# A change to a kernel

A Trainium2 kernel in raw Bass. Each change is traced through the code before it is run; then its result is given, and at the end why.

## The inputs

From the reference program:

~~~python
D_MODEL = 1024
BATCH = 1
SEQ = 256
DEPTH = 2
GRID_W = 64
MEM_LEN = 256
HEAD_DIM = 64
DA_HEADS = 4
DA_VDIM = 2 * HEAD_DIM
DA_QK = DA_HEADS * 2 * HEAD_DIM
DA_V = DA_HEADS * DA_VDIM
Q_BLOCK = 128
NA_HEADS = 8
NA_W = NA_HEADS * HEAD_DIM
NA_WIN_ROWS = 8
NA_WIN_COLS = 16
NA_QCOLS = 16
NA_KCOLS = 32
SC_W = 512
SC_K = 3
N_BRANCH = 3
BRANCH_W = 512
IN_SPLITS = (DA_QK, DA_QK, DA_V, NA_W, NA_W, NA_W, SC_W, SC_W, SC_W, N_BRANCH * D_MODEL)
IN_COLS = 7680
XA_HEADS = 4
XA_DIM = D_MODEL // XA_HEADS
D_FF = 2816
FFN_K = 3
ROPE_THETA = 10000.0
LN_EPS = 1e-5
DEPTH_2 = 1
N_MEM = 256
MAX_POS_OFFSET = 1024
BLOCK = 128
RMS_EPS = 1e-6
NEG_INF = -1e30
MLA_HEADS = 8
MLA_NOPE = 64
MLA_ROPE = 32
MLA_V = 64
MLA_QK_DIM = MLA_NOPE + MLA_ROPE
MLA_Q_RANK = 384
MLA_KV_RANK = 256
MLA_WIDTH = MLA_HEADS * MLA_V
DIL_PAIRS = ((128, 1), (512, 4), (2048, 16))
DIL_GROUPS = 3
DIL_HEADS_PER_GROUP = 4
DIL_HEADS = DIL_GROUPS * DIL_HEADS_PER_GROUP
DIL_HEAD_DIM = 128
MEM_HEADS = 4
def setup_inputs(seed=0):
    out = dict(first_inputs(seed))
    for name, value in second_inputs(seed + 1).items():
        if name != "x":
            out[name + "_2"] = value
    return out
def setup_inputs(seed=0):
    import zlib
    import numpy as np
    out = dict(_drawn_inputs(seed))
    spreads = {}
    factors = {'lam_q1': 4.107,
     'lam_q2': 3.223,
     'lam_k2': 4.772,
     'subln_g': 8.0,
     'rpb': 23.43,
     'ffn_conv_b': 8.0,
     'mla_q_norm_2': 9.408,
     'g_mem_2': 3.516,
     'conv_b_2': 6.963,
     'mla_kv_norm_2': 2.877}
    for name, (base, spread) in spreads.items():
        noise = np.random.default_rng([zlib.crc32(name.encode()), seed]).standard_normal(out[name].shape)
        drawn = base * np.exp(spread * noise) if base else spread * noise
        out[name] = __import__('jax').numpy.asarray(drawn.astype(out[name].dtype))
    for name, factor in factors.items():
        out[name] = (out[name] * factor).astype(out[name].dtype)
    return out
~~~

## The kernel

This version passes the check below. Parts that the changes do not touch are left out, as marked.

~~~python
from contextlib import ExitStack
import numpy as np
import concourse.bass as bass
from concourse import mybir
F32 = mybir.dt.float32
F32R = mybir.dt.float32r
I32 = mybir.dt.int32
ACT = mybir.ActivationFunctionType
ALU = mybir.AluOpType
AX = mybir.AxisListType
P = 128
T = 256
# ... lines 13 to 19 left out
HALF_TILES = 4
# ... lines 21 to 35 left out
NJ = 6
def columns(*parts):
    at, n = {}, 0
    for name, width in parts:
        at[name] = n
# ... lines 41 to 49 stand in the diff
                       ("g_pre_ffn", DC), ("conv_w", 6 * FC), ("conv_b", 2 * FC))
COL_N = max(COL1_N, COL2_N)
SLOPES = np.exp2(-8.0 * np.arange(1, 13, dtype=np.float64) / 12).astype(np.float32).reshape(4, 3).T
COUNTS = {
# ... lines 54 to 72 left out
    "mem2_tile1_ready": (0, 0, 1, 0),
    "squares_done": (0, 0, 0, 18),
    "cT_hi_ready": (0, 0, 0, 3),
# ... lines 76 to 82 stand in the diff
    "x_tile0_ready": (1, 3, 3, 0),
    "x_ready": (1, 3, 3, 0),
    "lam_sums": (0, 1, 1, 0),
    "rope_ready": (0, 4, 4, 5),
# ... lines 87 to 106 left out
    "bias_built": (16, 16, 0, 0),
    "bias_in": (0, 1, 1, 0),
    "memT_saved": (0, 2, 0, 0),
# ... lines 110 to 115 stand in the diff
    "mem_rest_in": (1, 0, 0, 0),
    "x_in": (1, 0, 0, 0),
    "tables_in": (1, 0, 0, 0),
# ... lines 119 to 123 left out
        self.name, self.sem, self.unit, self.stage = name, sem, unit, stage
        self.counts = COUNTS.get(name, (0, 0, 0, 0))
    def at(self, n):
        return self.sem, self.unit * (self.stage.base(self) + n + 1)
    def last(self):
        return self.at(self.stage.said[self.name] - 1)
    def more(self):
        self.stage.count(self)
        return self.sem, self.unit
class Counter(Signal):
    def at(self, n):
        return self.sem, self.unit * (n + 1)
# ... lines 136 to 161 left out
def build(nc, a, out):
    stage = Stage()
    ctx = ExitStack()
    with ctx:
        def signal(name, unit=1):
            return Signal(name, ctx.enter_context(nc.semaphore(name)), unit, stage)
# ... lines 168 to 177 left out
        for name, width in sizes:
# ... lines 179 to 192 left out
        yT = sb("attn_outputs", 12 * T, "y")
# ... lines 194 to 196 left out
        const = sb("constants", CONST_N, "const")
# ... lines 198 to 207 left out
        def mat(tile, c0, n, w=T):
            return tile[:, c0:c0 + n * w].rearrange("p (c w) -> p c w", w=w)
# ... lines 210 to 220 left out
        ones = const[:, CONST["ones"]:CONST["ones"] + P]
        cos2 = const[:, CONST["cos"]:CONST["cos"] + 2 * T]
        sin2 = const[:, CONST["sin"]:CONST["sin"] + 2 * T]
        qa, ka = mat(area, 0, 4), mat(area, 4 * T, 4)
# ... lines 225 to 231 left out
        conv_tmp = mat(z_tok, 0, 4)
        ya_rms = mat(z_tok, 4 * T, 4)
        raw = mat(big, 0, 8)
        scratch = mat(e_ring, 2048, 2, 512)
        xq, xk = mat(area, 0, 8), mat(keep, 0, 8)
        xv = mat(area, 16 * T, 2, D)
        qm = mat(z_tok, 0, 8)
        km = mat(area, 0, 8)
        vm = mat(area, 8 * T, 2, 512)
        mk, mq = mat(keep, 0, 4), mat(area, 16 * T, 4)
        mv = mat(keep, 4 * T, 2, 512)
        dq, dk = mat(area, 24 * T, 12), mat(area, 36 * T, 12)
        dv = mat(area, 0, 2, 1536)
# ... lines 245 to 250 stand in the diff
        distm = z_tok[:, 0:2 * 512].rearrange("p (g w) -> p g w", g=2)
        merge_tmp = mat(z_tok, 0, 4, 512)
        blank = pT[:, 0:P]
        gain_tmp = mat(pT, 0, 4, 512)
        mem_tok = mat(area, 0, 2, D)
# ... lines 256 to 258 left out
        def cconst(name, i=0):
            return const[:, CONST[name] + i:CONST[name] + i + 1]
        ps = [ctx.enter_context(nc.psum_tensor(f"general{b}", [P, 512], F32)) for b in range(4)]
        sc = [ctx.enter_context(nc.psum_tensor(f"scores{b}", [P, 512], F32)) for b in range(2)]
        tp = ctx.enter_context(nc.psum_tensor("probs_transposed", [P, 512], F32))
        po = ctx.enter_context(nc.psum_tensor("attention_out", [P, 512], F32))
# ... lines 265 to 278 left out
        cT_hi = signal("cT_hi_ready")
# ... lines 280 to 288 left out
        full = [counter(f"general_full{b}") for b in range(5)]
# ... lines 290 to 299 left out
        dve_step = signal("dve_step")
# ... lines 301 to 311 left out
        rope_ready = signal("rope_ready")
# ... lines 313 to 320 left out
        lam_sum = signal("lam_sums")
        lam_exp = signal("lam_exp")
        angle_ready = signal("angle_ready")
# ... lines 324 to 329 stand in the diff
        mem2_factors = signal("mem2_factors")
        mem2_tile0 = signal("mem2_tile0_ready")
        mem2_tile1 = signal("mem2_tile1_ready")
# ... lines 333 to 338 left out
        FILLS, LAST_USE, AT, DOWN_HALF, GAINED = {}, {}, {}, {}, {}
# ... lines 340 to 365 left out
        def bank_of(key):
            return ps[fill_of(key)[0]]
        def when_full(key):
            b, n = fill_of(key)
            return full[b].at(n)
        def when_read(key, stage_name=None):
            b, n = fill_of(key, stage_name)
            return free[b].at(n)
        def read(key):
            return free[fill_of(key)[0]].more()
# ... lines 376 to 443 left out
        def _(pe):
            state = {"tile": 0, "bank": 0, "uses": [0] * 5}
            def open_bank(key, b=None):
                if b is None:
                    b = state["bank"] % 4
                    state["bank"] += 1
                n = state["uses"][b]
                state["uses"][b] += 1
                FILLS[(stage.name, key)] = (b, n)
                if n > 0:
                    pe.wait_ge(*free[b].at(n - 1))
                return b
# ... lines 456 to 551 left out
            def scores(j):
# ... lines 553 to 557 left out
                for g in range(parts_of(name)):
# ... lines 559 to 566 left out
                    dst = sc[n % 2]
# ... lines 568 to 753 left out
            def as_ready(name, stage_name=None):
                return lambda kc: pe.wait_ge(*when_read((name, kc // 2), stage_name)) if kc % 2 == 0 else None
# ... lines 756 to 767 left out
            def last_output_block():
                keys = (("wo", 3), ("wo", 4))
                g0 = state["tile"]
                for t, key in enumerate(keys):
# ... lines 772 to 779 left out
                    ins.then_inc(*full[b].more())
# ... lines 781 to 784 left out
            def ffn(source, spare):
                for i in range(FPAIR):
                    linear(("gt", i), XT, DC, True, before=as_ready(source) if i == 0 else None)
                    linear(("up", i), XT, DC, True)
                    if i == 1 and spare:
                        pe.wait_ge(*when_read(spare))
# ... lines 791 to 816 left out
            for l in range(DEPTH):
                stage.enter(("l0", "l1")[l])
                source = (("pro", "xT0"), ("l0", "ln2"))[l]
                for name in ("qa", "ka"):
                    for i in range(2):
                        linear((name, i), XT, DC, True, before=as_ready(source[1], source[0]) if (name, i) == ("qa", 0)
                               else None)
                for i in range(2):
# ... lines 825 to 836 stand in the diff
                if l == 1:
                    pe.wait_ge(*when_read(("xk", 3), "l0"))
                pe.wait_ge(*rope_ready.at(3))
                pe.wait_ge(*when_read(("va", 1)))
                held = attention("da", da_fillers)
                for key in (("qn", 0), ("qn", 1), ("kn", 0), ("kn", 1), ("vn", 0), ("vn", 1)):
                    pe.wait_ge(*when_read(key))
# ... lines 844 to 854 left out
                pe.wait_ge(*when_read(("xk", 3), "pro" if l == 0 else "l0"))
                pe.wait_ge(*when_read(("xq", 0)))
                pe.wait_ge(*when_read(("xv", 1)))
# ... lines 858 to 876 left out
                if l == 1:
                    for i in range(4):
                        pe.wait_ge(*when_read(("mem2T", i)))
# ... lines 880 to 897 left out
            for i in range(3):
                b = open_bank(("cT", i))
                for c in range(2):
                    lo, w = ((2 * i + c) * P, P) if 2 * i + c < 5 else (576, 96)
                    for t in range(2):
                        ins = nc.tensor.transpose(ps[b][0:w, c * T + t * P:c * T + t * P + P], cz[:, t, lo:lo + w],
                                                  ident)
                ins.then_inc(*full[b].more())
                AT[(stage.name, ("cT", i))] = state["tile"] // HALF_TILES
            filler(("gate", 6))
            for i in range(3):
                pe.wait_ge(*when_read(("cT", i)))
            for i in range(4):
                linear(("uq", i), XO, 3, True, m=96)
            for i in range(2):
                linear(("uk", i), [part[:, 3:5, :] for part in XO], 2, True)
# ... lines 914 to 928 stand in the diff
                filler(key)
            pe.wait_ge(*rope_ready.at(4))
            for key in (("uk", 0), ("uk", 1), ("uv", 0), ("uv", 1)):
                pe.wait_ge(*when_read(key))
# ... lines 933 to 936 left out
            for key in blocks("dq", 0, 6) + blocks("dk", 0, 5):
                pe.wait_ge(*when_read(key))
            held = attention("dil", dil_fillers)
            for key in (("mq", 0), ("mq", 1)):
                pe.wait_ge(*when_read(key))
# ... lines 942 to 960 left out
        def _(act):
            cursor = {"half": 0}
            def split_to(limit):
                for h in range(cursor["half"], limit):
# ... lines 965 to 968 left out
                cursor["half"] = max(cursor["half"], limit)
            def reach(key):
                split_to(split_limit(AT[(stage.name, key)]))
            def evacuate(key, dst, func=ACT.Copy, **kw):
                reach(key)
# ... lines 974 to 979 stand in the diff
                    reach((name, i))
                    act.wait_ge(*when_full((name, i)))
                    src = bank_of((name, i))
                    for c in range(2):
                        part, o = src[:, c * T:c * T + T], gain_tmp[:, i, c * T:c * T + T]
                        if bias is None:
                            ins = nc.scalar.activation(o, part, ACT.Copy, scale=gain(2 * i + c))
                        else:
                            ins = nc.scalar.activation(o, part, ACT.Identity, bias=bias(2 * i + c),
# ... lines 989 to 992 left out
            def gains_parts(name, gain, order=(natural, natural)):
                GAINED[(stage.name, name)] = stage.said.get(x_gained.name, 0)
                for k in range(DC):
                    if k >= 4:
                        split_to(AT[(stage.name, (name, k // 2))] + 2 * (k // 2) - 2)
                    act.wait_ge(*when_full((name, k // 2)))
# ... lines 999 to 1044 left out
            def attn_out(j):
# ... lines 1046 to 1050 left out
                if name in ("da", "dil"):
                    c = 8 + (i // 2 if name == "da" else i)
                    dst, src = yT3[:, c, :], po[:, 0:T]
                    if name == "dil":
                        dst, src = natural(dst), regrouped(src)
                    nc.scalar.activation(dst, src, ACT.Copy).then_inc(*po_read.more())
                else:
                    dst, src = out_place(name, i)
                    nc.scalar.activation(dst[0], src, ACT.Copy).then_inc(*out_hi.more())
            def filler(key):
                kind, i = key
                if kind == "gate":
                    reach(key)
                    act.wait_ge(*when_full(key))
                    src = bank_of(key)
                    if stage.kind == "layer":
                        if i == 0:
                            act.wait_ge(*(mt_saved.at(1) if stage.layer == 0 else mt_in.at(-1)))
                        nc.scalar.activation(big3[:, 2 * i:2 * i + 2, :],
                                             src[:, :].rearrange("p (c w) -> p c w", w=T), ACT.Tanh,
                                             scale=0.5).then_inc(*read(key))
                    else:
# ... lines 1073 to 1077 left out
                        ins.then_inc(*read(key))
                elif kind in ("gc", "gb", "kn", "xk", "xq", "mk", "mq", "dq", "dk"):
                    dst = {"gc": gc, "gb": gb, "kn": kn, "xk": xk, "xq": xq, "mk": mk, "mq": mq, "dq": dq,
                           "dk": dk}[kind]
                    evacuate(key, dst[:, 2 * i:2 * i + 2, :])
                elif kind in ("vn", "xv", "mv", "dv"):
                    dst = {"vn": vn, "xv": xv, "mv": mv, "dv": dv}[kind]
# ... lines 1085 to 1111 left out
            def ya_roots():
                for i in range(2):
                    reach(("ss", i))
                    act.wait_ge(*when_full(("ss", i)))
                    src = bank_of(("ss", i))
                    nc.scalar.activation(ya_rms[:, 2 * i:2 * i + 2, :],
                                         src[:, :].rearrange("p (c w) -> p c w", w=T), ACT.Sqrt,
                                         bias=cconst("eps_ln"), scale=1.0 / P).then_inc(*read(("ss", i)))
# ... lines 1120 to 1129 left out
            def ffn(gates_too, packed, w, b):
                def first_tap(i, k, which):
                    reach((which, i))
                    act.wait_ge(*when_full((which, i)))
# ... lines 1134 to 1143 left out
                for i in range(FPAIR + 1):
                    if i < FPAIR:
                        first_tap(i, 0, "gt")
                    if i >= 1:
                        act.wait_ge(*when_read(("gt", i - 1)))
# ... lines 1149 to 1155 left out
            for i in range(DC // 2):
                act.wait_ge(*when_full(("memT", i)))
                src = bank_of(("memT", i))
# ... lines 1159 to 1165 left out
            gains("xT0", lambda c: cconst("emb_g", c), lambda c: cconst("emb_b", c))
            filler(("xk", 3))
            for l in range(DEPTH):
# ... lines 1169 to 1174 stand in the diff
                    evacuate(("qn", i), qn[:, 2 * i:2 * i + 2, :])
                    if i == 0:
                        act.wait_ge(*lam_sum.at(0))
# ... lines 1178 to 1181 left out
                reach(("mix", 3))
# ... lines 1183 to 1209 left out
                if l == 0:
                    layer_norm(2)
                    split_to(AT[(stage.name, ("xk", 2))] + SPLIT - 2)
                    act.wait_ge(*when_full(("xk", 2)))
                    nc.scalar.activation(xk[:, 4:6, :], bank_of(("xk", 2))[:, :].rearrange("p (c w) -> p c w", w=T),
                                         ACT.Copy).then_inc(*read(("xk", 2)))
# ... lines 1216 to 1222 left out
            def mean_square(src, width, n0, first=None, both=None):
# ... lines 1224 to 1231 left out
                nc.scalar.activation(nst[:, n0 + 8:n0 + 10], nst[:, n0:n0 + 2], ACT.Sqrt,
                                         bias=cconst("eps_rms"), scale=1.0 / width).then_inc(*std_ready.more())
            def evacuate_only(key, dst):
                act.wait_ge(*when_full(key))
                nc.scalar.activation(dst, bank_of(key)[:, :].rearrange("p (c w) -> p c w", w=T),
                                     ACT.Copy).then_inc(*read(key))
# ... lines 1238 to 1246 left out
            for c in range(2):
                part = slice(c * 512, c * 512 + 512)
# ... lines 1249 to 1263 left out
            act.wait_ge(*when_read(("c", 2)))
# ... lines 1265 to 1272 left out
            for i in range(3):
                reach(("cT", i))
                act.wait_ge(*when_full(("cT", i)))
                src = bank_of(("cT", i))
                for c in range(2):
# ... lines 1278 to 1280 left out
                        ins = nc.scalar.activation(natural(XO[0][:, k, :]), regrouped(src[:, c * T:c * T + T]), ACT.Copy,
                                                   scale=g)
                    else:
# ... lines 1284 to 1289 stand in the diff
            nc.scalar.activation(sin2[64:96, T:2 * T], angle[64:96, :], ACT.Sin)
            nc.scalar.activation(half_sine[64:96, :], angle[64:96, :], ACT.Sin, scale=0.5).then_inc(*sin_ready.more())
            for i in range(4):
                reach(("uq", i))
                act.wait_ge(*when_full(("uq", i)))
# ... lines 1295 to 1300 stand in the diff
                src = bank_of(("uk", i))
                for par in range(2):
                    ins = nc.scalar.activation(km[0:64, 4 * i + par:4 * i + par + 3:2, :],
                                               src[64 * par:64 * par + 64, :].rearrange("p (c w) -> p c w", w=T),
                                               ACT.Copy)
                ins.then_inc(*read(("uk", i)))
# ... lines 1307 to 1313 left out
            for cb in range(3):
                reach(("wo", cb))
                act.wait_ge(*when_full(("wo", cb)))
# ... lines 1317 to 1322 left out
            def output_square(t):
                key = ("wo", 3 + t)
                reach(key)
                act.wait_ge(*when_full(key))
# ... lines 1327 to 1364 left out
        def _(dve):
# ... lines 1366 to 1374 left out
            def reach(key):
                split_to(split_limit(AT[(stage.name, key)]))
            def low(dst, src, hi):
                return nc.vector.tensor_tensor(dst, src, hi.bitcast(F32), ALU.subtract)
            def gains(name, dst, between=None, pairs=range(DC // 2)):
                for i in pairs:
# ... lines 1381 to 1386 left out
                    low(lo, src, hi).then_inc(*read((name, i)))
                    if between:
                        between(i)
            def gains_parts(name, gain, order=(natural, natural)):
                for k in range(DC):
# ... lines 1392 to 1399 left out
                    if k % 2:
                        ins.then_inc(*read((name, k // 2)))
# ... lines 1402 to 1419 left out
            def next_x(n, within=None):
                dve.wait_ge(*rows_in.at(n))
                for t in range(2):
# ... lines 1423 to 1428 left out
                    nc.vector.tensor_tensor(x3[:, t, :], x3[:, t, :], rows[:, D:2 * D],
                                            ALU.add).then_inc(*(x_tile0, x_ready)[t].more())
            def residual_norm(name, k, n, between=None):
                dve.wait_ge(*x_ready.at(k))
                for cb in range(4):
# ... lines 1434 to 1436 left out
                    dve.wait_ge(*when_full((name, cb)))
                    src = bank_of((name, cb))
                    at = slice(cb * T, cb * T + T)
                    nc.vector.scalar_tensor_tensor(z3[:, :, at], x3[:, :, at], ALPHA, halves(src),
                                                           ALU.mult, ALU.add).then_inc(*read((name, cb)))
                    dve.wait_ge(*when_read((name, cb)))
# ... lines 1443 to 1446 left out
            def residual_down(k):
                dve.wait_ge(*x_ready.at(k))
                for t in range(2):
                    for c in range(2):
                        at = slice(c * 512, c * 512 + 512)
                        dve.wait_ge(*down_full.at(2 * t + c))
                        nc.vector.scalar_tensor_tensor(z3[:, t, at], x3[:, t, at], ALPHA, down[2 * t + c][:, :],
                                                       ALU.mult, ALU.add).then_inc(*dve_step.more())
# ... lines 1455 to 1458 left out
            def last_norm():
# ... lines 1460 to 1471 left out
                nc.vector.scalar_tensor_tensor(x3[:, 0, :], z3[:, 0, :], nst[:, 54:55], rows[:, D:2 * D],
                                               ALU.mult, ALU.add).then_inc(*x_tile0.more())
# ... lines 1474 to 1477 left out
                split_to(DOWN_HALF[(stage.name, FPAIR - 1)] + SPLIT + 1)
                for c in range(2):
                    part = slice(c * 512, c * 512 + 512)
# ... lines 1481 to 1495 stand in the diff
                number = NUM[stage.kind][0]
                reach(("scores", j))
                if name in ("na", "mla", "dil"):
                    need_exp_buffer(dve, j)
                for g in range(parts_of(name)):
# ... lines 1501 to 1504 left out
                    if name == "na":
                        for t in range(2):
                            j0 = 2 * (1 - t)
                            ins = nc.vector.scalar_tensor_tensor(
                                e[:, t * T:t * T + T], src[:, t * T:t * T + T], SCALE[name],
                                bias_tab[:, i, j0:j0 + 4, :].rearrange("p j k -> p (j k)"), ALU.mult, ALU.add)
# ... lines 1511 to 1560 left out
            def filler(key):
                kind, i = key
                if kind == "hc":
                    dve.wait_ge(*when_read(("gc", i)))
                    dve.wait_ge(*when_full(key))
                    src = bank_of(key)
                    nc.vector.tensor_tensor(cin[:, 2 * i:2 * i + 2, :], gc[:, 2 * i:2 * i + 2, :], halves(src),
                                                    ALU.mult).then_inc(*read(key))
            def attn_out(j):
# ... lines 1570 to 1575 left out
                dst, src = out_place(name, i)
                low(dst[1], src, dst[0]).then_inc(*po_read.more())
# ... lines 1578 to 1591 left out
            def gated_conv(chunks):
                for c in chunks:
# ... lines 1594 to 1598 left out
                    src, dst = cin[:, c, :], conv_tmp[:, c, :]
# ... lines 1600 to 1632 left out
            def merge(order):
                for cb in range(4):
                    for n, br in enumerate(order):
# ... lines 1636 to 1642 left out
                        if n == 0:
                            nc.vector.scalar_tensor_tensor(acc, gate, 1.0, halves(src), ALU.add,
                                                           ALU.mult).then_inc(*read(key))
                            continue
                        nc.vector.scalar_tensor_tensor(tmp, gate, 1.0, halves(src), ALU.add,
                                                       ALU.mult).then_inc(*read(key))
                        dve.wait_ge(*when_read(key))
                        nc.vector.tensor_tensor(acc, acc, tmp, ALU.add).then_inc(*merge_step.more())
# ... lines 1651 to 1657 left out
            def ffn(gates_too, packed, w):
                def outer_taps(i, k, which):
# ... lines 1660 to 1676 left out
                    ins.then_inc(*read((which, i)))
                def product(i):
                    prod = sbuf(i)
                    dve.wait_ge(*silu_done.at(i))
                    if gates_too:
                        dve.wait_ge(*when_read(("up", i)))
                        nc.vector.tensor_tensor(prod, prod, cbuf(i % 2, 1), ALU.mult).then_inc(*dve_step.more())
                        dve.wait_ge(*dve_step.last())
                    else:
                        dve.wait_ge(*when_full(("up", i)))
                        src = bank_of(("up", i))
                        nc.vector.tensor_tensor(prod, prod, src[:, :], ALU.mult).then_inc(*read(("up", i)))
                        dve.wait_ge(*when_read(("up", i)))
# ... lines 1690 to 1712 left out
            for i in range(DC // 2):
                dve.wait_ge(*mem_hi.at(i))
                low(MT[1][:, 2 * i:2 * i + 2, :], halves(bank_of(("memT", i))),
                    MT[0][:, 2 * i:2 * i + 2, :]).then_inc(*read(("memT", i)))
# ... lines 1717 to 1725 left out
            reach(("xk", 3))
            next_x(0)
            for l in range(DEPTH):
# ... lines 1729 to 1735 left out
                dve.wait_ge(*dve_step.last())
                nc.vector.tensor_reduce(nst[:, 56:58], prod, AX.X, ALU.add).then_inc(*lam_sum.more())
                nc.vector.tensor_tensor(nst[:, 61:62], colp("subln"), colp("one_minus"), ALU.mult)
# ... lines 1739 to 1745 stand in the diff
                dve.wait_ge(*dve_step.last())
                nc.vector.tensor_tensor(nst[:, 60:61], nst[:, 62:63], colp("lam_init"),
                                        ALU.subtract).then_inc(*dve_step.more())
# ... lines 1749 to 1788 left out
            nc.vector.tensor_scalar(nst[:, 3:4], nst[:, 1:2], 1.0 / D, EPS_RMS, ALU.mult,
                                    ALU.add).then_inc(*sums_ready.more())
# ... lines 1791 to 1802 left out
            ang, trn, red = turns[64:96, :], half_sine[64:96, :], angle[64:96, :]
            nc.vector.tensor_copy(ang, pos_int[64:96, :]).then_inc(*dve_step.more())
            dve.wait_ge(*dve_step.last())
            nc.vector.tensor_scalar(ang, ang, const[64:96, CONST["inv"]:CONST["inv"] + 1], None,
                                    ALU.mult).then_inc(*dve_step.more())
            dve.wait_ge(*dve_step.last())
            nc.vector.tensor_scalar(trn, ang, 1.0 / (2 * np.pi), ROUND, ALU.mult, ALU.add).then_inc(*dve_step.more())
# ... lines 1810 to 1812 left out
            nc.vector.scalar_tensor_tensor(red, trn, -TWO_PI[0], ang, ALU.mult, ALU.add).then_inc(*dve_step.more())
            dve.wait_ge(*dve_step.last())
            nc.vector.scalar_tensor_tensor(red, trn, -TWO_PI[1], red, ALU.mult, ALU.add).then_inc(*dve_step.more())
            dve.wait_ge(*dve_step.last())
            nc.vector.scalar_tensor_tensor(red, trn, -TWO_PI[2], red, ALU.mult, ALU.add).then_inc(*dve_step.more())
# ... lines 1818 to 1826 left out
            for i in range(3):
                reach(("cT", i))
                dve.wait_ge(*cT_hi.at(i))
# ... lines 1830 to 1835 left out
                ins.then_inc(*read(("cT", i)))
# ... lines 1837 to 1840 left out
            for c in range(2):
                ins = nc.vector.tensor_scalar(cos2[64:96, c * T:c * T + T], turns[64:96, :], -2.0, 1.0,
                                              ALU.mult, ALU.add)
            ins.then_inc(*dve_step.more())
# ... lines 1845 to 1870 stand in the diff
            dve.wait_ge(*dil_in.at(0))
            attention("dil", dil_fillers)
            attention("mem", mem_fillers, {1: ya_split})
            merge((0, 1, 2))
            dve.wait_ge(*rows_in.at(0))
            for cb in range(3):
                at = slice(cb * T, cb * T + T)
                reach(("wo", cb))
                dve.wait_ge(*squares_done.at(WO_SQUARES + cb))
                nc.vector.tensor_tensor(z3[:, :, at], halves(bank_of(("wo", cb))),
                                        rows[:, at].unsqueeze(1).to_broadcast([P, 2, T]),
                                        ALU.mult).then_inc(*read(("wo", cb)))
            reach(("wo", 3))
            nc.vector.tensor_reduce(nst[:, 72:74], block_sums[:, :, 0:3], AX.X, ALU.add).then_inc(*dve_step.more())
            dve.wait_ge(*dve_step.last())
            nc.vector.tensor_scalar(nst[:, 72:74], nst[:, 72:74], 1.0 / D, EPS_RMS, ALU.mult,
                                    ALU.add).then_inc(*sums_ready.more())
            def output_sum(t):
                at = slice(3 * T, 4 * T)
                dve.wait_ge(*squares_done.at(WO_SQUARES + (3, 5)[t]))
                nc.vector.tensor_tensor(z3[:, t, at], bank_of(("wo", 3 + t))[:, 0:T], rows[:, at],
                                        ALU.mult).then_inc(*read(("wo", 3 + t)))
# ... lines 1893 to 1895 left out
                dve.wait_ge(*when_read(("wo", 3 + t)))
                for c in range(2):
                    part = slice(c * 512, c * 512 + 512)
                    nc.vector.scalar_tensor_tensor(x3[:, t, part], z3[:, t, part], nst[:, 16 + t:17 + t],
                                                   x3[:, t, part], ALU.mult, ALU.add).then_inc(*sum_ready.more())
            def first_half_mean(t):
                dve.wait_ge(*squares_done.at(WO_SQUARES + (4, 7)[t]))
                nc.vector.tensor_scalar(nst[:, 74 + t:75 + t], nst[:, 76 + 2 * t:77 + 2 * t], 1.0 / D, EPS_RMS, ALU.mult,
                                        ALU.add).then_inc(*sums_ready.more())
# ... lines 1905 to 1908 left out
            for cb in range(3):
                dve.wait_ge(*when_read(("wo", cb)))
# ... lines 1911 to 1917 left out
            for c in range(2):
                part = slice(c * 512, c * 512 + 512)
                nc.vector.tensor_scalar(z3[:, 1, part], x3[:, 1, part], nst[:, 19:20], None, ALU.mult).then_inc(*xhat1.more())
# ... lines 1921 to 1924 left out
            for t in range(2):
                for c in range(2):
                    part = slice(c * 512, c * 512 + 512)
# ... lines 1928 to 1931 left out
                    if c == 0:
                        nc.vector.tensor_scalar(nst[:, 84 + t:85 + t], nst[:, 80 + 2 * t:81 + 2 * t], 1.0 / D, EPS_RMS,
                                                ALU.mult, ALU.add).then_inc(*sums_ready.more())
# ... lines 1935 to 1937 left out
                for c in range(2):
                    part = slice(c * 512, c * 512 + 512)
                    nc.vector.scalar_tensor_tensor(x3[:, t, part], z3[:, t, part], nst[:, 20 + t:21 + t],
                                                   x3[:, t, part], ALU.mult, ALU.add).then_inc(*out_ready.more())
        @block.gpsimd
        def _(pool):
# ... lines 1944 to 1948 left out
            def build_bias(l):
                for h in range(RPB_H):
                    for s in range(2):
# ... lines 1952 to 1954 left out
                        dst = a["bias_scratch"][l, 64 * s:64 * s + 64, h * NJ * 64:(h + 1) * NJ * 64]
                        pool.dma_start(dst.rearrange("p (j k) -> j p k", j=NJ), src).then_inc(*bias_built.more())
# ... lines 1957 to 1962 left out
            for l in range(DEPTH):
# ... lines 1964 to 1967 left out
                if l == 0:
                    for k in range(2):
                        part, copy = mem_parts(k)
# ... lines 1971 to 1979 left out
                for k in range(2):
                    part, copy = mem_parts(k)
# ... lines 1982 to 2004 left out
        def _(sp):
# ... lines 2006 to 2010 left out
            for c in range(2):
                part = slice(c * 512, c * 512 + 512)
# ... lines 2013 to 2019 left out
            for h in range(RAW, HALVES):
                sp.wait_ge(*lo_done.at(h - RAW))
                load_half(h)
                if h == 2 * RAW:
                    sp.dma_start(const[:, CONST_FIRST:CONST_N],
                                 a["const"][:, CONST_FIRST:CONST_N]).then_inc(*tables_in.more())
# ... lines 2026 to 2043 left out
def stream_of(i):
# ... lines 2045 to 2051 left out
        t += [tiles_of(cuts[n]) for n in ("qa", "ka", "va", "qn", "gc", "hc", "gb", "kn", "vn")]
# ... lines 2053 to 2064 left out
    uq = i["w_uq_2"][0].reshape(384, 4, 192)
    uq = np.concatenate([uq, np.zeros((384, 4, 64), uq.dtype)], 2).reshape(384, 1024)
# ... lines 2067 to 2091 left out
def cols_of(i):
    pages = np.zeros((DEPTH + 1, P, COL_N), np.float32)
    def put(page, at, name, value):
        pages[page, :, at[name]:at[name] + value.shape[1]] = value
    def taps(w):
        return w.reshape(3, -1, P).transpose(2, 1, 0).reshape(P, -1)
    for l in range(DEPTH):
# ... lines 2099 to 2105 left out
        put(l, COL1, "ffn_w", taps(i["ffn_conv_w"][l]))
        put(l, COL1, "ffn_b", chunked(i["ffn_conv_b"][l]))
        lam = np.concatenate([i["lam_q1"][l], i["lam_k1"][l], i["lam_q2"][l], i["lam_k2"][l]])
        put(l, COL1, "lam", np.broadcast_to(lam, (P, 256)))
    put(DEPTH - 1, COL1, "g_mem", chunked(i["g_mem_2"][0]))
    for name, key in (("g_pre_mix", "g_pre_mix_2"), ("q_norm", "mla_q_norm_2"),
                      ("kv_norm", "mla_kv_norm_2"), ("b_gate", "b_gate_2"), ("g_pre_ffn", "g_pre_ffn_2"),
                      ("conv_b", "conv_b_2")):
        put(DEPTH, COL2, name, chunked(i[key][0]))
    put(DEPTH, COL2, "conv_w", taps(i["conv_w_2"][0]))
    return pages
def const_of(i):
    c = np.zeros((P, CONST_N), np.float32)
    def put(name, value):
# ... lines 2120 to 2135 stand in the diff
    put("na_mask", np.where((k >= start) & (k < start + 16), 0.0, NEG))
# ... lines 2137 to 2149 stand in the diff
    put("emb_b", chunked(i["emb_ln_b"]))
    return c
def distances():
    token = np.arange(T).reshape(-1, RESIDUES).T.reshape(-1)
    def block(q, k, window, d):
        dist = q[:, None] - k[None, :]
        return np.where((dist >= 0) & (dist % d == 0) & (dist <= window), dist, 1e33)
# ... lines 2157 to 2160 left out
    return np.concatenate(out, 1).astype(np.float32)
def kernel(**inputs):
# ... lines 2163 to 2175 left out
    aps["bias_scratch"] = nc.dram_tensor("bias_scratch", (DEPTH, P, RPB_H * NJ * 64), F32, kind="Internal").ap()
# ... lines 2177 to 2181 left out
~~~

## The check

Each version is built for the chip and then run in the instruction-level simulator with its race detector on. The run must end, and the outputs must be finite and agree with the reference within bounds. A version can fail by a data race, a semaphore race, a deadlock, NaN or inf, wrong values, a read of memory that it has not written, or a refusal by the build. The simulator fills memory that was never written with NaN and refuses most reads of bytes that still belong to an earlier tile.

## Change 1, to the kernel above

~~~diff
--- before.py
+++ after.py
@@ -41,9 +41,9 @@
         n += width
     return at, n
 CONST, CONST_N = columns(("ident", P), ("inv", 1), ("eps_ln", 1), ("eps_rms", 1), ("emb_g", DC), ("emb_b", DC),
-                         ("rot1", P), ("cos", 2 * T), ("sin", 2 * T), ("ones", P), ("na_mask", 64),
-                         ("causal", 384), ("rot2", 96))
-CONST_FIRST = CONST["rot1"]
+                         ("cos", 2 * T), ("sin", 2 * T), ("ones", P), ("na_mask", 64),
+                         ("causal", 384))
+CONST_FIRST = CONST["cos"]
 COL1, COL1_N = columns(("ln_g", 3 * DC), ("ln_b", 3 * DC), ("subln", 1), ("one_minus", 1), ("lam_init", 1),
                        ("sc_w", 12), ("ffn_w", 3 * FC), ("ffn_b", FC), ("lam", 256), ("g_mem", DC))
 COL2, COL2_N = columns(("g_pre_mix", DC), ("q_norm", 3), ("kv_norm", 2), ("b_gate", 24),
@@ -76,7 +76,7 @@
     "sin_ready": (0, 0, 0, 1),
     "ya_hi_ready": (0, 0, 0, 1),
     "idle_work_set": (1, 0, 0, 0),
-    "dve_step": (8, 133, 133, 97),
+    "dve_step": (8, 137, 137, 102),
     "var_ready": (1, 3, 3, 0),
     "norm_factors_ready": (1, 3, 2, 3),
     "xhat_tile0_ready": (1, 3, 2, 3),
@@ -110,6 +110,7 @@
     "memT_in": (0, 2, 2, 0),
     "mem2_in": (0, 0, 1, 0),
     "pos_in": (0, 0, 0, 1),
+    "swapped_in": (0, 8, 8, 4),
     "dil_in": (0, 0, 0, 1),
     "const_in": (1, 0, 0, 0),
     "mem_in": (1, 0, 0, 0),
@@ -245,6 +246,7 @@
         mem2 = mat(area, 8 * T, 2, D)
         cz = mat(e_ring, 0, 2, 768)
         kraw = big[:, 0:T]
+        swapped = mat(yT, 0, 9)
         angle, half_sine = big[:, 2 * T:3 * T], big[:, 3 * T:4 * T]
         turns, pos_int = big[:, 4 * T:5 * T], big[:, 5 * T:6 * T].bitcast(I32)
         junk = mat(yT, 0, 2, D)
@@ -324,6 +326,7 @@
         sin_ready = signal("sin_ready")
         dil_in = signal("dil_in", 16)
         pos_in = signal("pos_in", 16)
+        swapped_in = signal("swapped_in", 16)
         mem2_in = signal("mem2_in", 16)
         mem2_squared = signal("mem2_squared")
         mem2_std = signal("mem2_std")
@@ -825,12 +828,8 @@
                     linear(("va", i), XT, DC, False)
                 if l == 0:
                     pe.wait_ge(*tables_in.at(-1))
-                for n, (name, i) in enumerate((("qa", 0), ("qa", 1), ("ka", 0), ("ka", 1))):
-                    pe.wait_ge(*when_read((name, i)))
-                    b = open_bank(("rot", n))
-                    AT[(stage.name, ("rot", n))] = state["tile"] // HALF_TILES
-                    nc.tensor.matmul(ps[b][:, :], const[:, CONST["rot1"]:CONST["rot1"] + P],
-                                         raw[:, 2 * n:2 * n + 2, :], start=True, stop=True).then_inc(*full[b].more())
+                for n in range(4):
+                    AT[(stage.name, ("rope", n))] = state["tile"] // HALF_TILES
                     if n % 2:
                         linear(("qn", n // 2), XT, DC, True)
                 filler(("gc", 0))
@@ -914,15 +913,7 @@
             for i in range(2):
                 linear(("uv", i), [part[:, 3:5, :] for part in XO], 2, False)
             for i in range(5):
-                b = open_bank(("rot2", i))
-                AT[(stage.name, ("rot2", i))] = state["tile"] // HALF_TILES
-                if i < 4:
-                    pe.wait_ge(*when_read(("uq", i)))
-                    src = qm[64:96, 2 * i:2 * i + 2, :]
-                else:
-                    src = kraw[64:96, :]
-                nc.tensor.matmul(ps[b][0:96, 0:512 if i < 4 else T], const[64:96, CONST["rot2"]:CONST["rot2"] + 96],
-                                     src, start=True, stop=True).then_inc(*full[b].more())
+                AT[(stage.name, ("rope", i))] = state["tile"] // HALF_TILES
                 if i == 1:
                     filler(("gate", 7))
             for key in (("dq", 0), ("dq", 1)):
@@ -974,6 +965,9 @@
                 act.wait_ge(*when_full(key))
                 src = bank_of(key)
                 nc.scalar.activation(dst, src[:, :].rearrange("p (c w) -> p c w", w=T), func, **kw).then_inc(*read(key))
+            def swap(dst, src, p0, width):
+                nc.scalar.dma_start(dst[p0:p0 + width], src[p0 + width:p0 + 2 * width]).then_inc(*swapped_in.more())
+                nc.scalar.dma_start(dst[p0 + width:p0 + 2 * width], src[p0:p0 + width]).then_inc(*swapped_in.more())
             def gains(name, gain, bias, between=None):
                 GAINED[(stage.name, name)] = stage.said.get(x_gained.name, 0)
                 for i in range(DC // 2):
@@ -1169,6 +1163,11 @@
                 stage.enter(("l0", "l1")[l])
                 for n, (name, i) in enumerate((("qa", 0), ("qa", 1), ("ka", 0), ("ka", 1))):
                     evacuate((name, i), raw[:, 2 * n:2 * n + 2, :])
+                    if i == 1:
+                        for k in range(2):
+                            act.wait_ge(*when_read((name, k)))
+                        for p0 in (0, 64):
+                            swap(swapped[:, 2 * n - 2:2 * n + 2, :], raw[:, 2 * n - 2:2 * n + 2, :], p0, 32)
                 for i in range(2):
                     evacuate(("va", i), va[:, :, i * T:i * T + T])
                 for i in range(2):
@@ -1284,6 +1283,8 @@
                         ins = nc.scalar.activation(natural(kraw[64:96, :]), regrouped(src[64:96, c * T:c * T + T]),
                                                    ACT.Copy)
                 ins.then_inc(*cT_hi.more())
+            act.wait_ge(*cT_hi.at(2))
+            swap(swapped[:, 8, :], kraw, 64, 16)
             filler(("gate", 6))
             act.wait_ge(*angle_ready.at(0))
             nc.scalar.activation(sin2[64:96, 0:T], angle[64:96, :], ACT.Sin)
@@ -1295,6 +1296,9 @@
                 src = bank_of(("uq", i))
                 nc.scalar.activation(qm[0:96, 2 * i:2 * i + 2, :], src[0:96, :].rearrange("p (c w) -> p c w", w=T),
                                      ACT.Copy).then_inc(*read(("uq", i)))
+            for i in range(4):
+                act.wait_ge(*when_read(("uq", i)))
+            swap(swapped[:, 0:8, :], qm, 64, 16)
             for i in range(2):
                 reach(("uk", i))
                 act.wait_ge(*when_full(("uk", i)))
@@ -1481,15 +1485,12 @@
                     nc.vector.scalar_tensor_tensor(x3[:, 1, part], z3[:, 1, part], nst[:, 55:56],
                                                    rows[:, D + c * 512:D + c * 512 + 512],
                                                    ALU.mult, ALU.add).then_inc(*(x_half, x_ready)[c].more())
-            def rope(n, rot, x_raw, cosine, sine, dst, sc_a, sc_b):
-                reach(rot)
-                dve.wait_ge(*when_full(rot))
-                src = bank_of(rot)
+            def rope(n, x_raw, x_swapped, cosine, sine, dst, sc_a, sc_b):
                 if n > 0:
                     dve.wait_ge(*rope_ready.at(n - 1))
                 nc.vector.tensor_tensor(sc_a, x_raw, cosine, ALU.mult)
-                nc.vector.tensor_tensor(sc_b, src[:, :], sine, ALU.mult).then_inc(*read(rot))
-                dve.wait_ge(*when_read(rot))
+                nc.vector.tensor_tensor(sc_b, x_swapped, sine, ALU.mult).then_inc(*dve_step.more())
+                dve.wait_ge(*dve_step.last())
                 nc.vector.tensor_tensor(dst, sc_a, sc_b, ALU.add).then_inc(*rope_ready.more())
             def maxima(j):
                 name, i = ORDER[stage.kind][j]
@@ -1739,7 +1740,10 @@
                 for n in range(4):
                     dst = (qa, ka)[n // 2][:, 2 * (n % 2):2 * (n % 2) + 2, :].rearrange("p c w -> p (c w)")
                     x_raw = raw[:, 2 * n:2 * n + 2, :].rearrange("p c w -> p (c w)")
-                    rope(n, ("rot", n), x_raw, cos2, sin2, dst, scratch[:, 0, :], scratch[:, 1, :])
+                    x_swapped = swapped[:, 2 * n:2 * n + 2, :].rearrange("p c w -> p (c w)")
+                    reach(("rope", n))
+                    dve.wait_ge(*swapped_in.at(4 * (n // 2) + 3))
+                    rope(n, x_raw, x_swapped, cos2, sin2, dst, scratch[:, 0, :], scratch[:, 1, :])
                 dve.wait_ge(*lam_exp.at(0))
                 nc.vector.tensor_tensor(nst[:, 62:63], nst[:, 59:60], nst[:, 58:59],
                                         ALU.subtract).then_inc(*dve_step.more())
@@ -1845,26 +1849,16 @@
             dve.wait_ge(*dve_step.last())
             for n in range(4):
                 part = qm[64:96, 2 * n:2 * n + 2, :].rearrange("p c w -> p (c w)")
-                src_key = ("rot2", n)
-                reach(src_key)
-                dve.wait_ge(*when_full(src_key))
-                src = bank_of(src_key)
-                if n > 0:
-                    dve.wait_ge(*rope_ready.at(n - 1))
-                nc.vector.tensor_tensor(scratch[64:96, 0, :], part, cos2[64:96, :], ALU.mult)
-                nc.vector.tensor_tensor(scratch[64:96, 1, :], src[64:96, :], sin2[64:96, :],
-                                        ALU.mult).then_inc(*read(src_key))
-                dve.wait_ge(*when_read(src_key))
-                nc.vector.tensor_tensor(part, scratch[64:96, 0, :], scratch[64:96, 1, :],
-                                        ALU.add).then_inc(*rope_ready.more())
-            reach(("rot2", 4))
-            dve.wait_ge(*when_full(("rot2", 4)))
-            src = bank_of(("rot2", 4))
+                reach(("rope", n))
+                dve.wait_ge(*swapped_in.at(3))
+                rope(n, part, swapped[64:96, 2 * n:2 * n + 2, :].rearrange("p c w -> p (c w)"), cos2[64:96, :],
+                     sin2[64:96, :], part, scratch[64:96, 0, :], scratch[64:96, 1, :])
+            reach(("rope", 4))
             dve.wait_ge(*rope_ready.at(3))
             nc.vector.tensor_tensor(scratch[64:96, 0, 0:T], kraw[64:96, :], cos2[64:96, 0:T], ALU.mult)
-            nc.vector.tensor_tensor(scratch[64:96, 1, 0:T], src[64:96, 0:T], sin2[64:96, 0:T],
-                                    ALU.mult).then_inc(*read(("rot2", 4)))
-            dve.wait_ge(*when_read(("rot2", 4)))
+            nc.vector.tensor_tensor(scratch[64:96, 1, 0:T], swapped[64:96, 8, :], sin2[64:96, 0:T],
+                                    ALU.mult).then_inc(*dve_step.more())
+            dve.wait_ge(*dve_step.last())
             nc.vector.tensor_tensor(km[64:96, :, :], scratch[64:96, 0:1, 0:T].to_broadcast([32, 8, T]),
                                         scratch[64:96, 1:2, 0:T].to_broadcast([32, 8, T]), ALU.add).then_inc(*rope_ready.more())
             attention("mla", mla_fillers)
@@ -2120,16 +2114,11 @@
         c[:value.shape[0], CONST[name]:CONST[name] + value.shape[1]] = value
     put("ident", np.eye(P))
     half = 32
-    rot = np.zeros((P, P))
-    for m in range(0, P, 64):
-        for d in range(half):
-            rot[m + d + half, m + d] = -1
-            rot[m + d, m + d + half] = 1
-    put("rot1", rot)
     inv = np.float32(10000.0) ** (-np.arange(half, dtype=np.float32) * np.float32(2.0) / np.float32(64))
     ang = (np.arange(T, dtype=np.float32)[None, :] * inv.astype(np.float32)[:, None]).astype(np.float32)
     put("cos", np.tile(np.cos(ang.astype(np.float64)), (4, 2)))
-    put("sin", np.tile(np.sin(ang.astype(np.float64)), (4, 2)))
+    sine = np.sin(ang.astype(np.float64))
+    put("sin", np.tile(np.concatenate([-sine, sine]), (2, 2)))
     put("ones", np.ones((P, P)))
     q, k = np.arange(P)[:, None] % 64, np.arange(64)[None, :]
     start = np.clip(q - 8, 0, 48)
@@ -2137,13 +2126,8 @@
     qi, ki = np.arange(P)[:, None], np.arange(P)[None, :]
     diag = np.where(ki <= qi, 0.0, NEG)
     put("causal", np.concatenate([diag, np.zeros((P, P)), diag], 1))
-    rot = np.zeros((P, 96))
-    for d in range(16):
-        rot[64 + d + 16, 64 + d] = -1
-        rot[64 + d, 64 + d + 16] = 1
-    put("rot2", rot)
     inv2 = np.float32(10000.0) ** (-np.arange(16, dtype=np.float32) / np.float32(16))
-    put("inv", np.tile(inv2, 8)[:, None])
+    put("inv", np.tile(np.concatenate([-inv2, inv2]), 4)[:, None])
     put("eps_ln", np.full((P, 1), EPS_LN))
     put("eps_rms", np.full((P, 1), EPS_RMS))
     put("emb_g", chunked(i["emb_ln_g"]))
~~~

### Trace

1. The hunks, in the diff's order.
 - `CONST`: `rot1` (128 columns) and `rot2` (96) go, and `CONST_FIRST` becomes `CONST["cos"]`.
 - `COUNTS`: `dve_step` goes from (8,133,133,97) to (8,137,137,102); new `swapped_in` (0,8,8,4).
 - Views: `swapped = mat(yT, 0, 9)`, columns 0 to 9T of `yT`.
 - Signals: `swapped_in`, unit 16, one semaphore.
 - PE, layers: four rot matmuls go and `AT` entries `("rope", n)` replace them.
 - PE, second block: five rot2 matmuls and the `uq` waits go.
 - ScalarE: new `swap`, two DMAs each; called four times per layer, twice in the second block.
 - VectorE: `rope` reads `x_swapped` in SBUF instead of a PSUM bank; callers wait on `swapped_in`.
 - Host: `sin` and `inv` get signs; the rot tables go.

2. Is the algebra kept? The old table had `rot[m + d + half, m + d] = -1`, so output row m+d was -x[m+d+32] and row m+d+32 was +x[m+d]. `swap(..., p0, 32)` with p0 = 0 and 64 gives dst[0:32]=src[32:64], dst[32:64]=src[0:32], then 64..128 the same way. The sign is in `np.tile(np.concatenate([-sine, sine]), (2, 2))`, 64 rows tiled to 128, minus on rows 0..31 and 64..95. This agrees.

3. The second block uses p0=64, width 16: rows 64..79 get 80..95 and the reverse. `inv` is 32 rows tiled 4 times, so rows 64..79 hold -inv2. The sine turns negative there; the cosine is formed as 1 - 2·turns, which with turns the square of the half sine is even. The value of `ROUND` is left out, so rounding of negative turns is not traceable to the last bit; no fault is shown by a printed line.

4. Counts. Each layer has four `rope` calls, each now with one `dve_step`: 133+4 = 137. The second block has four calls plus the `kraw` one: 97+5 = 102. `swapped_in`: per layer two names × two p0 × two DMAs = 8; second block 2+2 = 4. All agree.

5. Sizes and indices. At n=1 the slice is `2 * n - 2:2 * n + 2` = 0:4, at n=3 it is 4:8; `rope` n reads 2n:2n+2. Chunk 8 serves `kraw`. Nine chunks fit in the twelve of `yT`. DMA between two SBUF places with 32 or 16 partitions shifts partitions by dim 0 only, which is legal. The dtype of `yT` is set in left-out lines; a float32r destination would be a cast for this queue, which the printed lines do not settle.

6. Is `yT` free when written? In a layer, ScalarE issues the DMA after `act.wait_ge(*when_read((name, k)))`. That evacuation follows a PE matmul of the new layer, and PE matmuls complete in order, so previous PE reads of `yT` are done. The next `yT` writers shown, `attn_out`, follow scores that PE holds with `pe.wait_ge(*rope_ready.at(3))`. In the second block `junk` is the earlier occupant; later ScalarE work waits `cT_hi.at(2)`, after its own earlier writes. The attention there follows `rope_ready.at(4)`. Unprinted uses of `yT` remain unknown.

7. Removed waits. PE formerly waited for `("uq", i)` reads before rot2; MLA scores read `qm[0:96]`. Chain now: ScalarE waits for all four `uq` reads, issues the `qm` swap, VectorE waits `swapped_in.at(3)`, raises `rope_ready`, and PE waits `rope_ready.at(4)`. That closes the read. The DMA's source `qm` is overwritten in place by `rope` only after `swapped_in.at(3)`.

8. Second block waits. `kraw` DMAs are increments 0 and 1, `qm` DMAs 2 and 3; `at(3)` asks 16·(base+4), the stage's total. Nothing else can fill that count, since no further DMA uses this signal there. This is exact, and it covers `swapped[64:96, 8, :]` as well.

9. Layer waits. In l0 the base is 0, as the prologue count is 0. VectorE does `dve.wait_ge(*swapped_in.at(4 * (n // 2) + 3))`: n=0 and 1 ask for 16·4 = 64, n=2 and 3 ask for 128. `qa` issues four DMAs, at most 64; `ka` issues four more on the same semaphore, up to 128. Can a `ka` increment help meet the wait for 64?

10. What holds the `ka` DMAs back? ScalarE evacuates `ka` 0 and 1, waits `when_read(("ka", 0))` and `when_read(("ka", 1))`, then calls `swap`. None of these waits on `swapped_in`, nor on `rope_ready`. The only waiter for `qa`'s DMAs is VectorE, whose progress `ka`'s PE work and evacuation do not need in the printed lines. So all eight may be in flight together.

11. Does the queue order them? All are issued from ScalarE. The Trainium skill's DMA page says completion is not FIFO per issuing engine: a DMA is spread over up to 16 engines that each post +1 when their own share lands, and two in-flight DMAs sharing one semaphore can pass a wait before the earlier has landed. A slow engine can owe one increment of a `qa` DMA while another engine has already posted one for `ka`: the sum is 64 with a `qa` chunk unfinished.

12. Consequence for n=0: `tensor_tensor(sc_b, x_swapped, sine, ...)` may read `swapped` rows not yet written. In l1 the same occurs at base 128: the wait is 192 and the possible total 256. The final waits at 128 and 256 are exact. Across the layers nothing overlaps, since l0's `at(7)` precedes its attention.

13. Other new accesses: `raw` as DMA source is reused by the gate tanh writes into `big3`. The printed lines give the `rope` path as order for attention fillers: n=2 needs 128, hence all eight DMAs landed, before `rope_ready.at(3)`. Deadlock is not seen: ScalarE waits only on its own reads, whose increments precede the wait.

14. Weighing. Arithmetic, counts, in-place use and second-block waits hold. The weak point is the layer wait at 64 on a semaphore that `ka`'s unordered DMAs also raise. The timing gap between `qa` and `ka` may hide wrong data in a run, yet the order is not enforced, and a checker of semaphores meets the ambiguous wait at the first `rope` of layer 0, alongside the possible unordered read behind it. The unseen dtype of `yT` and value of `ROUND` are lesser risks. The forecast is a semaphore race.

Verdict before the run: it fails with a semaphore race (chance of passing: 27 in 100).

### Result

The version failed with a semaphore race.

~~~text
SemaphoreRace: DVE (I-17545) waits for semaphore $172 swapped_in >= 64, which can be met by Activation (I-14716) (incremented it to 16), Activation (I-14717) (incremented it to 32), Activation (I-14718) (incremented it to 48), Activation (I-14719) (incremented it to 64) and also by Activation (I-14738) (incremented it to 80), Activation (I-14739) (incremented it to 96), Activation (I-14740) (incremented it to 112), Activation (I-14741) (incremented it to 128): on hardware the wait may pass after either.
~~~

## Trying a fix

Step 11 found it: the wait for `swapped_in >= 64` is `at(3)` of layer 0. I-14716 to I-14719 are `qa`'s four DMAs, I-14738 to I-14741 `ka`'s. A repair must count all eight before the first `rope`; one changed wait does so without another semaphore.

~~~diff
--- before.py
+++ after.py
@@ -1743,5 +1743,5 @@
                     x_swapped = swapped[:, 2 * n:2 * n + 2, :].rearrange("p c w -> p (c w)")
                     reach(("rope", n))
-                    dve.wait_ge(*swapped_in.at(4 * (n // 2) + 3))
+                    dve.wait_ge(*swapped_in.at(7))
                     rope(n, x_raw, x_swapped, cos2, sin2, dst, scratch[:, 0, :], scratch[:, 1, :])
                 dve.wait_ge(*lam_exp.at(0))
~~~

Each layer now waits for its total, 128 in l0 and 256 in l1, so no uncounted increment of the stage remains; those of the next stage follow attention, which follows `rope_ready`. No count changes. `reach(("rope", 0))` already covers the tiles of `ka`, so a deadlock is unlikely. The remaining risk is a hidden fault: an unprinted use of `yT` beside the new DMA writes, or the negative turns in the second block. Chance of passing: 82 in 100.

The patched version passed the check.

The pass confirms that waits of 128 and 256 leave the checker nothing ambiguous; the version was not run on a chip. The patch cures the fault but adds more order than needed: `rope` 0 and 1 now wait for the `ka` copies too, an overlap given up. "A repair must count all eight" is too strong: a second semaphore for `ka` would also do. What `reach(("rope", 0))` covers was a guess at the left-out `split_limit`. No other place needs mending.

## Why change 1 failed

Among DMA increments of 16 each, as here, a wait for at least a count that the waiter does not already know to be met is sound only if every increment it does not count is ordered after the wait, or after the increments it counts. The `ka` increments were neither: by the Trainium skill's DMA page, engines finish independently. Before the change, `when_full(rot)` on a matmul protected these lines.

A result on a chip could be wrong: by that page, `rope` may read `swapped` rows that have not landed. Not run on a chip.

The trace in hindsight. The forecast was right. Steps 9 to 11 decided it, and they hold. Recounted: 133+4 = 137, 97+5 = 102, eight `swapped_in` per layer and four after, layer waits of 64, 128, 192 and 256.

Steps 5 (dtype of `yT`), 3 (`ROUND`) and 6 (other uses of `yT`) rested on left-out lines. The patched version keeps `swapped = mat(yT, 0, 9)` and the new sine tables, so it settles those doubts for the check, not for a chip. No run showed a second fault.

To carry over. When a change sends several groups of DMAs through one semaphore, check for each wait on a partial total that the next group can be issued only after that wait has passed, or only after the increments it counts have all arrived; otherwise wait for the full total, or give each group its own semaphore.
